# A change to a kernel

A Trainium2 kernel in raw Bass for eight cores. Each change is traced through the code before it is run; then its result is given, and at the end why.

## The inputs

From the reference program:

~~~python
D_MODEL = 1024
BATCH = 1
SEQ = 1024
DEPTH = 1
N_MIXERS = 2
N_CONV_LAYERS = (DEPTH + N_MIXERS - 1) // N_MIXERS
N_ATTN_LAYERS = DEPTH // N_MIXERS
CONV_KERNEL = 31
CONV_EXPAND = 2
HEAD_DIM = 128
HEADS_PER_GROUP = D_MODEL // HEAD_DIM
DILATED_GROUPS = ((128, 1), (512, 4), (2048, 16))
N_GROUPS = len(DILATED_GROUPS)
N_TOTAL_HEADS = N_GROUPS * HEADS_PER_GROUP
GROUP_WIDTH = HEADS_PER_GROUP * HEAD_DIM
QKV_WIDTH = N_GROUPS * 3 * GROUP_WIDTH
BLOCK = 128
ALIBI_MAX = 8.0
D_FF = 2816
FFN_KERNEL = 3
EPS = 1e-6
kernel_name = "hybrid_conformer_dilated_attn_convffn"
_drawn_inputs = setup_inputs
def setup_inputs(seed: int = 0) -> dict:
    key = jax.random.key(seed)
    ks = jax.random.split(key, 24)
    f32 = jnp.float32
    nrm = lambda k, shape, scale: jax.random.normal(k, shape, f32) * scale
    D, Lc, La = D_MODEL, N_CONV_LAYERS, N_ATTN_LAYERS
    return {
        "x": jax.random.normal(ks[0], (BATCH, SEQ, D), f32),
        "norm_mix": 1.0 + nrm(ks[1], (DEPTH, D), 0.02),
        "norm_ffn": 1.0 + nrm(ks[2], (DEPTH, D), 0.02),
        "cm_w_in": nrm(ks[3], (Lc, D, CONV_EXPAND * D), D ** -0.5),
        "cm_b_in": nrm(ks[4], (Lc, CONV_EXPAND * D), 0.02),
        "cm_dw": nrm(ks[5], (Lc, CONV_KERNEL, D), CONV_KERNEL ** -0.5),
        "cm_dw_b": nrm(ks[6], (Lc, D), 0.02),
        "cm_ln_g": 1.0 + nrm(ks[7], (Lc, D), 0.02),
        "cm_ln_b": nrm(ks[8], (Lc, D), 0.02),
        "cm_w_out": nrm(ks[9], (Lc, D, D), D ** -0.5),
        "cm_b_out": nrm(ks[10], (Lc, D), 0.02),
        "at_w_qkv": nrm(ks[11], (La, D, QKV_WIDTH), D ** -0.5),
        "at_q_norm": 1.0 + nrm(ks[12], (La, N_TOTAL_HEADS, HEAD_DIM), 0.02),
        "at_k_norm": 1.0 + nrm(ks[13], (La, N_TOTAL_HEADS, HEAD_DIM), 0.02),
        "at_w_out": nrm(ks[14], (La, GROUP_WIDTH, D), GROUP_WIDTH ** -0.5),
        "ff_w_up": nrm(ks[15], (DEPTH, D, 2 * D_FF), D ** -0.5),
        "ff_dw": nrm(ks[16], (DEPTH, FFN_KERNEL, 2 * D_FF), FFN_KERNEL ** -0.5),
        "ff_dw_b": nrm(ks[17], (DEPTH, 2 * D_FF), 0.02),
        "ff_w_down": nrm(ks[18], (DEPTH, D_FF, D), D_FF ** -0.5),
    }
def setup_inputs(seed=0):
    import zlib
    import numpy as np
    out = dict(_drawn_inputs(seed))
    spreads = {}
    factors = {'norm_mix': 4.163,
     'norm_ffn': 4.129,
     'cm_b_in': 4.276,
     'cm_ln_g': 4.179,
     'cm_ln_b': 5.058,
     'cm_b_out': 3.004,
     'ff_dw_b': 4.381,
     'cm_dw_b': 5.21}
    for name, (base, spread) in spreads.items():
        noise = np.random.default_rng([zlib.crc32(name.encode()), seed]).standard_normal(out[name].shape)
        drawn = base * np.exp(spread * noise) if base else spread * noise
        out[name] = __import__('jax').numpy.asarray(drawn.astype(out[name].dtype))
    for name, factor in factors.items():
        out[name] = (out[name] * factor).astype(out[name].dtype)
    return out
~~~

## The kernel

This version passes the check below. Parts that the changes do not touch are left out, as marked.

~~~python
from contextlib import ExitStack
import concourse.bass as bass
from concourse import mybir
F32 = mybir.dt.float32
F32R = mybir.dt.float32r
ALU = mybir.AluOpType
ACT = mybir.ActivationFunctionType
P = 128
EPS = 1e-6
CORES = 8
PE_TILE, PE_TAPS = 6, 23
def column_layout(KT, TAPS, NP, FFK):
    at, n = {}, 0
    for name, size in (("norm_mix", KT), ("norm_ffn", KT), ("b_in", 2 * KT), ("dw_b", KT), ("ln_g", KT), ("ln_b", KT),
                       ("b_out", KT), ("halo_mask", FFK - 1), ("dw", KT * TAPS), ("ff_dw", 2 * NP * FFK),
                       ("ff_dw_b", 2 * NP)):
        at[name] = n
        n += size
    return at, n
def conformer_ffn_core(nc, x, early_in, cols_in, diag_in, gate_in, value_in, w_in, w_out, w_up, w_down, out, TAPS, FFK):
    T, D = out.shape
    KT = D // P
    NP = w_up.shape[0]
    W = x.shape[2] * 2 // KT
    TC = T + FFK - 1
    PAD = TAPS - 1
    HALO = W - T
    assert HALO == PAD + FFK - 1 and T == P and KT == 8 and w_in.shape[0] == KT - 1
    at, NCOLS = column_layout(KT, TAPS, NP, FFK)
    EARLY = at["dw"]
    FIRST_TAPS = (18, 19, 18, 19, 18, 19, PE_TAPS, 20)
    DVE_TILES = tuple(c for c in range(KT) if c != PE_TILE)
    POOL_SUMS = [0]
    for taps in FIRST_TAPS:
        POOL_SUMS.append(POOL_SUMS[-1] + TAPS - taps - 1)
    PRODUCTS_BEFORE = (0, 6, 19, 31, 44, 56, 69, 77)
    SQUARES_AFTER = (83, 89)
    GLU_AT = {0: {16: 1}, 1: {15: 2}, 2: {13: 3}, 3: {11: 4}, 4: {8: 5}, 5: {6: 6}}
    JOIN_AT, JOIN_POOL_AT = 1, 5
    RING = 6
    RMS1_AFTER = 3
    LOAD_COLS, LOADS, KEEP_WARM, KEEP_WARM_CONV = 512, 9, 13, 9
    PACED_IN, PACE = 3, 4
    POOL_SCALED = (slice(4, 6), slice(6, 8))
    RESIDUALS_FIRST = 4
    SQUARES_FOLDED = {3: (1, 2, 3), 4: (4,), 5: (5,), 6: (6,)}
    SHIFT_TILES, SHIFT_AFTER = (0, 1, 2), 5
    SHIFT_PRODUCT = 66
    SHIFTED_LATE, SHIFT_AT = 5, (5, 11)
    STATS = (0, 1, 2, 3, 4, 5, 6, 7)
    BIG, SMALL = 8, 8
    CH = 1
    LAG = 2
    WD = LAG + 1
    NCH = KT // CH
    SUMMED = 2
    UNFOLDED = (4, 6)
    HALVES = (slice(0, KT // 2), slice(KT // 2, KT))
    B_GATE, B_A, B_STAT, B_PECONV = 0, 2, 7, 0
    B_IDLE = 5
    B_CONV = (4, 5)
    B_MEAN, B_VAR, B_RMS2 = 6, 7, 4
    B_OUT = (0, 1, 2, 3, 4, 5, 4, 5)
    B_DOWN = 6
    UP_BANKS = 6
    ctx = ExitStack()
    with ctx:
        def sb(name, shape, dt=F32):
            return ctx.enter_context(nc.sbuf_tensor(name, shape, dt))
        def sem(name):
            return ctx.enter_context(nc.semaphore(name))
        xT = sb("xT", [P, KT, W])
        sq = sb("sq", [P, KT, W])
        xg = sb("xg", [P, KT, W])
        first_tile = sb("first_tile", [P, 2, W])
        hT = sb("hT", [P, KT, W])
        uT = sb("uT", [P, KT, W])
        vT = sb("vT", [P, KT, TC])
        zT = sb("zT", [P, KT, TC])
        x2T = sb("x2T", [P, KT, TC])
        std = sb("std", [P, W])
        rstd = sb("rstd", [P, W])
        sig = sb("sig", [P, 2, W])
        prods = sb("prods", [P, RING, TC])
        pool_acc = sb("pool_acc", [P, 2, TC])
        pool_sum = sb("pool_sum", [P, 2, TC])
        pe_part = sb("pe_part", [P, TC])
        neg_shift = sb("neg_shift", [P, TC])
        off_sq = sb("off_sq", [P, TC])
        var = sb("var", [P, TC])
        cols = sb("cols", [P, NCOLS])
        ones = sb("ones", [P, P])
        ident = sb("ident", [P, P])
        counts = sb("counts", [P, LOAD_COLS], mybir.dt.int32)
        spread = sb("spread", [P, LOAD_COLS], F32R)
        zeros = sb("zeros", [P, W])
        eps = sb("eps", [P, 1])
        unread = sb("unread", [P, 1])
        diag = sb("diag", [P, PE_TAPS, P])
        big = sb("big", [P, BIG, 2, KT, P])
        small = sb("small", [P, SMALL, D])
        wd_hi = sb("wd_hi", [P, WD, D], F32R)
        wd_lo = sb("wd_lo", [P, WD, D], F32R)
        y_g = sb("y_g", [P, 2, T])
        y_v = sb("y_v", [P, 2, T])
# ... lines 106 to 110 left out
        ps = ctx.enter_context(nc.psum_tensor("ps", [P, 8, 512], F32))
        def col(name, n=0):
            o = at[name] + n
            return cols[:, o:o + 1]
        def tap_col(c, j):
            return col("dw", c * TAPS + j)
        x_loaded = [sem(f"x_loaded{n}") for n in range(2)]
        cols_loaded, taps_loaded, stored = sem("cols_loaded"), sem("taps_loaded"), sem("stored")
        gate0_loaded = [sem(f"gate0_loaded{n}") for n in range(2)]
        big_loaded = [sem(f"big_loaded{n}") for n in range(BIG)]
        small_loaded = [sem(f"small_loaded{n}") for n in range(SMALL)]
        zeros_ready = sem("zeros_ready")
        ones_ready, ident_zero, ident_ready = sem("ones_ready"), sem("ident_zero"), sem("ident_ready")
        diag_loaded = sem("diag_loaded")
        counts_ready, spread_ready = sem("counts_ready"), sem("spread_ready")
        x_squared = sem("x_squared")
        x_folded, rms1_summed, std1_ready, rstd1_ready, h1_ready, h1_pool_ready = (
            sem("x_folded"), sem("rms1_summed"), sem("std1_ready"), sem("rstd1_ready"), sem("h1_ready"),
            sem("h1_pool_ready"))
        xg_ready, first_scaled = sem("xg_ready"), sem("first_scaled")
        gate_done, a_done, sig_raw, sig_ready, glu_ready = (
            sem("gate_done"), sem("a_done"), sem("sig_raw"), sem("sig_ready"), sem("glu_ready"))
        dve_tap = [sem("dve_tap_even"), sem("dve_tap_odd")]
        dve_conv, dve_joined, product_ready, pool_tap, pe_conv, pe_conv_out = (
            sem("dve_conv"), sem("dve_joined"), sem("product_ready"), sem("pool_tap"), sem("pe_conv"),
            sem("pe_conv_out"))
        shift_summed, shift_ready, shifted, part_shifted, v_squared, off_ready, squares_ready = (
            sem("shift_summed"), sem("shift_ready"), sem("shifted"), sem("part_shifted"), sem("v_squared"),
            sem("off_ready"), sem("squares_ready"))
        off_squared, centred, var_ready, std_ready, rstd_ready, scaled, z_ready = (
            sem("off_squared"), sem("centred"), sem("var_ready"), sem("std_ready"),
            sem("rstd_ready"), sem("scaled"), sem("z_ready"))
        out_done, x2_ready, x2_squared, x2_folded, rms2_summed, std2_ready, rstd2_raw, rstd2_ready, h2_ready = (
            sem("out_done"), sem("x2_ready"), sem("x2_squared"), sem("x2_folded"), sem("rms2_summed"),
            sem("std2_ready"), sem("rstd2_raw"), sem("rstd2_ready"), sem("h2_ready"))
# ... lines 146 to 150 left out
            sem("silu_ready"), sem("act_ready"), sem("act_hi_ready"), sem("act_lo_ready"), sem("wd_hi_ready"),
            sem("wd_lo_ready"), sem("down_done"))
        summed = [sem(f"summed{n}") for n in range(2)]
        out_ready = [sem(f"out_ready{n}") for n in range(2)]
        def conv_slot(n, e):
            return ps[:, B_CONV[n % 2], e * 256:e * 256 + TC]
        shifted_ready, squared = {PE_TILE: (pe_conv_out, 1)}, {}
        for n, c in enumerate(DVE_TILES):
            shifted_ready[c] = (shifted, 1) if c < SHIFTED_LATE else (dve_conv, n + 1)
        for c in range(KT):
            squared[c] = max(c - SHIFTED_LATE + 2, 1)
        def up_tile(p, half):
            return first_tile[:, half, 0:TC] if p == 0 else ps[:, (2 * p + half) % UP_BANKS, 0:TC]
        block = ctx.enter_context(nc.Block())
        @block.sync
        def _(sp):
            def load_big(n, src):
                sp.dma_start(big[:, n % BIG].rearrange("p g k c -> p (g k c)"), src).then_inc(big_loaded[n % BIG], 16)
            def load_small(n, src):
                sp.dma_start(small[:, n % SMALL], src).then_inc(small_loaded[n % SMALL], 16)
            for n, k in enumerate(HALVES):
                sp.dma_start(xT[:, k, :].rearrange("p k w -> p (k w)"), x[n]).then_inc(x_loaded[n], 16)
            sp.dma_start(big[:, 0, 0, HALVES[1]].rearrange("p k c -> p (k c)"), gate_in[1]).then_inc(gate0_loaded[1], 16)
            sp.dma_start(big[:, 0, 1].rearrange("p k c -> p (k c)"), value_in).then_inc(big_loaded[0], 16)
            sp.dma_start(cols[:, EARLY:], cols_in).then_inc(taps_loaded, 16)
            for c in range(1, KT):
                load_big(c, w_in[c - 1])
            sp.dma_start(diag[:, :, :].rearrange("p j c -> p (j c)"), diag_in).then_inc(diag_loaded, 16)
            for m in range(KT):
                load_small(m, w_out[m])
            for p in range(BIG):
                sp.wait_ge(a_done, p + 1)
                load_big(KT + p, w_up[p])
            for p in range(SMALL):
                sp.wait_ge(out_done, p + 1)
                load_small(KT + p, w_down[p])
            for p in range(NP - SMALL):
                if p + BIG < NP:
                    sp.wait_ge(up_v, p + 1)
                    load_big(KT + BIG + p, w_up[p + BIG])
                sp.wait_ge(wd_lo_ready, p + 1)
                load_small(KT + SMALL + p, w_down[p + SMALL])
            sp.wait_ge(out_ready[0], 1)
            sp.dma_start(out[:, 0:D // 2], out_sb[:, 0:D // 2]).then_inc(stored, 16)
            sp.wait_ge(stored, 2 * 16)
        @block.gpsimd
        def _(pool):
            g = nc.gpsimd
            g.iota(counts[:, :], pattern=[[7919, LOAD_COLS]], base=-4194304, channel_multiplier=40503).then_inc(counts_ready, 1)
            g.memset(ones[:, :], 1.0 / D).then_inc(ones_ready, 1)
            g.memset(eps[:, :], EPS).then_inc(ones_ready, 1)
            g.memset(ident[:, :], 0.0).then_inc(ident_zero, 1)
            g.memset(zeros[:, :], 0.0).then_inc(zeros_ready, 1)
            pool.wait_ge(ident_zero, 1)
            g.affine_select(out=ident[:, :], in_=ident[:, :], compare_op=ALU.not_equal, fill=1.0, base=0,
                            pattern=[[-1, P]], channel_multiplier=1).then_inc(ident_ready, 1)
            pool.wait_ge(xg_ready, KT)
            pool.wait_ge(rstd1_ready, 1)
            for tiles in POOL_SCALED:
                g.tensor_tensor(hT[:, tiles, :], xg[:, tiles, :], rstd[:, :].unsqueeze(1).broadcast_to([P, 2, W]),
                                ALU.mult).then_inc(h1_pool_ready, 1)
            number = 0
            for c in range(KT):
                count = TAPS - FIRST_TAPS[c]
                for i in range(2, count + 1):
                    pool.wait_ge(product_ready, number + min(i + 1, count))
                    summed_so_far = POOL_SUMS[c] + (i - 2 if i == count else max(i - 3, 0))
                    if summed_so_far:
                        pool.wait_ge(pool_tap, summed_so_far)
                    acc = pool_acc[:, i % 2, :]
                    if i < count:
                        before = prods[:, (number + i - 2) % RING, :] if i < 4 else acc
                        ins = g.tensor_tensor(acc, before, prods[:, (number + i) % RING, :], ALU.add)
                    else:
                        n = DVE_TILES.index(c) if c != PE_TILE else 0
                        if n >= 2:
                            pool.wait_ge(dve_conv, n - 1)
                        dst = pe_part[:, :] if c == PE_TILE else pool_sum[:, n % 2, :]
                        ins = g.tensor_tensor(dst, pool_acc[:, 0, :], pool_acc[:, 1, :], ALU.add)
                    ins.then_inc(pool_tap, 1)
                number += count
                if c == PE_TILE:
                    pool.wait_ge(shift_ready, 1)
                    pool.wait_ge(pool_tap, POOL_SUMS[c + 1])
                    g.tensor_tensor(pe_part[:, :], pe_part[:, :], neg_shift[:, :], ALU.add).then_inc(part_shifted, 1)
            pool.wait_ge(h2_ready, KT)
            for p in range(NP):
                pool.wait_ge(wd_hi_ready, p + 1)
                g.tensor_tensor(wd_lo[:, p % WD, :], small[:, p % SMALL, :], wd_hi[:, p % WD, :].bitcast(F32),
                                ALU.subtract).then_inc(wd_lo_ready, 1)
        @block.scalar
        def _(a):
# ... lines 243 to 246 left out
            def load_table(func):
                s.activation(unread[:, :], eps[:, :], func)
# ... lines 249 to 251 left out
            for k in range(KT):
                if k == KT // 2:
                    a.wait_ge(x_loaded[1], 16)
                s.activation(xg[:, k, :], xT[:, k, :], ACT.Copy, scale=col("norm_mix", k)).then_inc(xg_ready, 1)
            a.wait_ge(rms1_summed, 1)
            s.activation(std[:, :], ps[:, B_STAT, 0:W], ACT.Sqrt, bias=eps[:, :]).then_inc(std1_ready, 1)
            load_table(ACT.Sigmoid)
            def sigmoid(c):
# ... lines 260 to 270 left out
                s.activation(sig[:, c % 2, 0:HALO], sig[:, c % 2, 0:HALO], ACT.Copy,
                             scale=col("halo_mask")).then_inc(sig_ready, 1)
            products = [(c, i) for c in range(KT) for i in range(TAPS - FIRST_TAPS[c])]
            def product(number):
                c, i = products[number]
                j = FIRST_TAPS[c] + i
                if i == 0:
                    a.wait_ge(glu_ready, c + 1)
                if number >= RING:
                    m, k = products[number - RING]
                    a.wait_ge(pool_tap, POOL_SUMS[m] + (k - 1 if k >= 2 else k + 1))
                s.activation(prods[:, number % RING, :], uT[:, c, j:j + TC], ACT.Copy,
                             scale=tap_col(c, j)).then_inc(product_ready, 1)
            def shift():
                a.wait_ge(shift_summed, 1)
                s.activation(neg_shift[:, :], ps[:, B_MEAN, 0:TC], ACT.Copy,
                             scale=-KT / len(SHIFT_TILES)).then_inc(shift_ready, 1)
            def square(first, end):
                a.wait_ge(*shifted_ready[end - 1])
                s.activation(sq[:, first:end, 0:TC], vT[:, first:end, :], ACT.Square).then_inc(v_squared, 1)
            a.wait_ge(taps_loaded, 16)
            ends = PRODUCTS_BEFORE[1:] + (len(products),)
            for c in range(KT):
                sigmoid(c)
                for number in range(PRODUCTS_BEFORE[c], ends[c]):
                    product(number)
                    if number == SHIFT_PRODUCT:
                        shift()
                    if number == SQUARES_AFTER[0]:
                        square(0, SHIFTED_LATE)
                    if number == SQUARES_AFTER[1]:
                        square(SHIFTED_LATE, SHIFTED_LATE + 1)
            load_table(ACT.Sqrt)
            for c in range(SHIFTED_LATE + 1, KT):
                if c == PE_TILE:
                    a.wait_ge(pe_conv, 1)
                    s.activation(vT[:, c, :], ps[:, B_PECONV, 0:TC], ACT.Identity, bias=col("dw_b", c)).then_inc(pe_conv_out, 1)
                square(c, c + 1)
            a.wait_ge(off_ready, 1)
            s.activation(off_sq[:, :], ps[:, B_MEAN, 0:TC], ACT.Square).then_inc(off_squared, 1)
            a.wait_ge(var_ready, 1)
            s.activation(std[:, 0:TC], var[:, :], ACT.Sqrt, bias=eps[:, :]).then_inc(std_ready, 1)
            for k in range(KT):
                a.wait_ge(scaled, k // CH + 1)
                s.activation(zT[:, k, :], vT[:, k, :], ACT.Silu, scale=col("ln_g", k),
                             bias=col("ln_b", k)).then_inc(z_ready, 1)
            load_table(ACT.Sqrt)
            for m in range(KT):
                a.wait_ge(x2_ready, m + 1)
                s.activation(sq[:, m, 0:TC], x2T[:, m, :], ACT.Square).then_inc(x2_squared, 1)
                s.activation(xg[:, m, 0:TC], x2T[:, m, :], ACT.Copy, scale=col("norm_ffn", m)).then_inc(x2g_ready, 1)
            a.wait_ge(rms2_summed, 1)
            s.activation(std[:, 0:TC], ps[:, B_RMS2, 0:TC], ACT.Sqrt, bias=eps[:, :]).then_inc(std2_ready, 1)
            def split_down(p):
                a.wait_ge(small_loaded[p % SMALL], 16 * (p // SMALL + 2))
                if p >= WD:
                    a.wait_ge(down_done, p - WD + 1)
                s.activation(wd_hi[:, p % WD, :], small[:, p % SMALL, :], ACT.Copy).then_inc(wd_hi_ready, 1)
            for p in range(NP):
                split_down(p)
                for half, y, done, first in ((0, y_g, up_g, g_first), (1, y_v, up_v, v_first)):
                    f = p + half * NP
                    if p == 0:
                        a.wait_ge(first_up_ready, half + 1)
                    else:
                        a.wait_ge(done, p + 1)
                    if p >= 2:
                        a.wait_ge(act_ready, p - 1)
                    s.activation(y[:, p % 2, :], up_tile(p, half)[:, FFK - 1:], ACT.Identity,
                                 scale=col("ff_dw", (FFK - 1) * 2 * NP + f), bias=col("ff_dw_b", f)).then_inc(first, 1)
                a.wait_ge(g_taps, p + 1)
                s.activation(silu_g[:, p % 2, :], y_g[:, p % 2, :], ACT.Silu).then_inc(silu_ready, 1)
                a.wait_ge(act_ready, p + 1)
                if p > LAG:
                    a.wait_ge(down_done, p - LAG)
                s.activation(act_hi[:, p % (LAG + 1), :], act[:, p % 2, :], ACT.Copy).then_inc(act_hi_ready, 1)
            a.wait_ge(summed[1], 1)
            s.activation(out_sb[:, D // 2:], ps[:, B_DOWN + 1, :], ACT.Copy).then_inc(out_ready[1], 1)
            a.wait_ge(out_ready[1], 1)
            a.dma_start(out[:, D // 2:], out_sb[:, D // 2:]).then_inc(stored, 16)
        @block.vector
        def _(dve):
            v = nc.vector
            dve.wait_ge(counts_ready, 1)
            v.tensor_scalar(spread[:, :], counts[:, :], 0.6180339, None, ALU.mult).then_inc(spread_ready, 1)
            def square(tiles):
                v.tensor_tensor(sq[:, tiles, :], xT[:, tiles, :], xT[:, tiles, :], ALU.mult).then_inc(x_squared, 1)
            dve.wait_ge(x_loaded[0], 16)
            square(HALVES[0])
            dve.wait_ge(x_squared, 1)
            v.tensor_tensor(sq[:, 0:SUMMED, :], sq[:, 0:SUMMED, :], sq[:, SUMMED:2 * SUMMED, :],
                            ALU.add).then_inc(x_folded, 1)
            dve.wait_ge(x_loaded[1], 16)
            for k in UNFOLDED:
                square(slice(k, k + 2))
            def scale_first(half, bank, done):
                dve.wait_ge(done, 1)
                v.tensor_tensor(first_tile[:, half, :], ps[:, bank, 0:W], rstd[:, :],
                                ALU.mult).then_inc(first_scaled, 1)
            def scale_x(tiles):
                v.tensor_tensor(hT[:, tiles, :], xg[:, tiles, :], rstd[:, :].unsqueeze(1).broadcast_to([P, KT // 2, W]),
                                ALU.mult).then_inc(h1_ready, 1)
            def glu(c):
                dve.wait_ge(sig_ready, c + 1)
                if c == 0:
                    dve.wait_ge(first_scaled, 2)
                    value = first_tile[:, 1, :]
                else:
                    dve.wait_ge(a_done, c + 1)
                    value = ps[:, B_A + c % 2, 0:W]
                v.scalar_tensor_tensor(out=uT[:, c, :], in0=value, scalar=col("b_in", c),
                                       in1=sig[:, c % 2, :], op0=ALU.add, op1=ALU.mult).then_inc(glu_ready, 1)
            next_glu = [0]
            def glu_up_to(c):
                while next_glu[0] <= c:
                    glu(next_glu[0])
                    next_glu[0] += 1
# ... lines 388 to 396 left out
            def join(n, ends):
                c = DVE_TILES[n]
                for e in range(2):
                    dve.wait_ge(dve_tap[e], ends[e])
                other = conv_slot(n, FIRST_TAPS[c] % 2)
                v.tensor_tensor(vT[:, c, :], vT[:, c, :], other, ALU.add).then_inc(dve_joined, 1)
            def join_pool(n):
                c = DVE_TILES[n]
                dve.wait_ge(dve_joined, n + 1)
                dve.wait_ge(pool_tap, POOL_SUMS[c + 1])
                v.tensor_tensor(vT[:, c, :], vT[:, c, :], pool_sum[:, n % 2, :], ALU.add).then_inc(dve_conv, 1)
# ... lines 408 to 422 left out
                        ins = v.tensor_scalar(acc, src, w, col("dw_b", c), ALU.mult, ALU.add)
# ... lines 424 to 449 left out
            def over_tiles(ap, width=TC):
                return ap.unsqueeze(1).broadcast_to([P, CH, width])
# ... lines 452 to 508 left out
        def _(pe):
            mm = nc.tensor.matmul
            def keep_busy(times):
                for n in range(times):
                    mm(ps[:, B_IDLE, 0:LOAD_COLS], spread[:, 0:P], spread[:, :], start=True, stop=True)
            def rest(bank, width):
                mm(ps[:, bank, 0:width], zeros[:, 0:P], zeros[:, 0:width], start=False, stop=False)
            pe.wait_ge(spread_ready, 1)
            keep_busy(LOADS)
            pe.wait_ge(zeros_ready, 1)
# ... lines 519 to 522 left out
            def rms1():
                for n, first in enumerate(UNFOLDED):
                    pe.wait_ge(x_squared, n + 2)
                    for k in (first, first + 1):
                        ins = mm(ps[:, B_STAT, 0:W], ones[:, :], sq[:, k, :], start=False, stop=(k == KT - 1))
                ins.then_inc(rms1_summed, 1)
            for c in range(KT):
                for half, bank, signal in ((0, B_GATE, gate_done), (1, B_A, a_done)):
                    if c or half:
                        pe.wait_ge(big_loaded[c], 16)
                    if c >= 2:
                        pe.wait_ge(glu_ready, c - 1)
                    for k in range(KT):
                        if c == half == 0:
                            pe.wait_ge(gate0_loaded[k * 2 // KT], 16)
# ... lines 538 to 546 left out
                        if c == half == 0 and k == RMS1_AFTER:
                            rms1()
                    ins.then_inc(signal, 1)
                if c == SHIFT_AFTER:
                    pe.wait_ge(dve_conv, len(SHIFT_TILES))
                    for k in SHIFT_TILES:
                        ins = mm(ps[:, B_MEAN, 0:TC], ones[:, :], vT[:, k, :], start=(k == SHIFT_TILES[0]),
                                 stop=(k == SHIFT_TILES[-1]))
                    ins.then_inc(shift_summed, 1)
            def stats():
                for c in STATS:
                    start, stop = c == STATS[0], c == STATS[-1]
                    if c == PE_TILE:
                        keep_busy(KEEP_WARM_CONV)
                    if c not in SHIFT_TILES:
                        pe.wait_ge(*shifted_ready[c])
                        off = mm(ps[:, B_MEAN, 0:TC], ones[:, :], vT[:, c, :], start=(c == off_tiles[0]), stop=stop)
                    pe.wait_ge(v_squared, squared[c])
                    squares = mm(ps[:, B_VAR, 0:TC], ones[:, :], sq[:, c, 0:TC], start=start, stop=stop)
                    if stop:
                        off.then_inc(off_ready, 1)
                        squares.then_inc(squares_ready, 1)
            off_tiles = [c for c in STATS if c not in SHIFT_TILES]
            pe.wait_ge(diag_loaded, 16)
            pe.wait_ge(glu_ready, PE_TILE + 1)
            for j in range(PE_TAPS):
                mm(ps[:, B_PECONV, 0:TC], diag[:, j, :], uT[:, PE_TILE, j:j + TC], start=(j == 0), stop=False)
            pe.wait_ge(ident_ready, 1)
            pe.wait_ge(part_shifted, 1)
            mm(ps[:, B_PECONV, 0:TC], ident[:, :], pe_part[:, :], start=False, stop=True).then_inc(pe_conv, 1)
            pe.wait_ge(shift_ready, 1)
            stats()
            keep_busy(KEEP_WARM)
            def out_tile(m, k):
                ins = mm(ps[:, B_OUT[m], 0:TC], small[:, m, k * P:(k + 1) * P], zT[:, k, :],
                         start=(k == 0), stop=(k == KT - 1))
                if k == KT - 1:
                    ins.then_inc(out_done, 1)
            for m in range(KT):
                pe.wait_ge(small_loaded[m], 16)
# ... lines 587 to 595 left out
            def residual(tiles):
                for k in tiles:
                    pe.wait_ge(x2_ready, k + 1)
                    n = k * P % 512
                    mm(ps[:, B_DOWN + k * P // 512, n:n + P], x2T[:, k, FFK - 1:], ident[:, :], start=(n == 0), stop=False,
                       is_transpose=True, skip_group_check=True)
# ... lines 602 to 642 left out
def kernel(x, norm_mix, norm_ffn, cm_w_in, cm_b_in, cm_dw, cm_dw_b, cm_ln_g, cm_ln_b, cm_w_out, cm_b_out,
# ... lines 644 to 648 left out
    taps, ffk, ff = cm_dw.shape[1], ff_dw.shape[1], ff_w_down.shape[1]
# ... lines 650 to 652 left out
    def columns(vec):
        return np.asarray(vec).reshape(-1, P).T
    w_in = np.asarray(cm_w_in)[0].reshape(kt, P, 2, kt, P)[:, :, ::-1].transpose(3, 1, 2, 0, 4).reshape(kt, P, -1)
    w_out = np.asarray(cm_w_out)[0].reshape(kt, P, kt, P).transpose(2, 1, 0, 3).reshape(kt, P, -1)
    w_up = np.asarray(ff_w_up)[0].reshape(kt, P, 2, npair, P).transpose(3, 1, 2, 0, 4).reshape(npair, P, -1)
    w_down = np.asarray(ff_w_down)[0].reshape(npair, P, d)
    gate, value = w_in[0][:, :d].reshape(P, 2, d // 2).transpose(1, 0, 2), w_in[0][:, d:]
    dw = np.asarray(cm_dw)[0].reshape(taps, kt, P).transpose(2, 1, 0)
    diag = np.zeros((P, PE_TAPS, P), np.float32)
    diag[np.arange(P), :, np.arange(P)] = dw[:, PE_TILE, :PE_TAPS]
    shared = {k: np.ascontiguousarray(v) for k, v in
              (("diag", diag.reshape(P, -1)), ("gate", gate), ("value", value), ("w_in", w_in[1:]), ("w_out", w_out), ("w_up", w_up), ("w_down", w_down))}
    x_padded = np.concatenate([np.zeros((halo, d), np.float32), np.asarray(x)[0]], axis=0)
    in_maps = []
    for core in range(CORES):
        mask = np.full((P, ffk - 1), 0.0 if core == 0 else 1.0, np.float32)
        table = np.concatenate(
            [columns(norm_mix), columns(norm_ffn), columns(cm_b_in), columns(cm_dw_b), columns(cm_ln_g),
# ... lines 671 to 677 left out
    aps = {k: nc.dram_tensor(f"in_{k}", v.shape, F32, kind="ExternalInput").ap() for k, v in arrays.items()}
    out = nc.dram_tensor("out", (t, d), F32, kind="ExternalOutput").ap()
# ... lines 680 to 684 left out
~~~

## The check

Each version is built for the chip and then run in the instruction-level simulator with its race detector on. The run must end, and the outputs must be finite and agree with the reference within bounds. A version can fail by a data race, a semaphore race, a deadlock, NaN or inf, wrong values, a read of memory that it has not written, or a refusal by the build. The simulator fills memory that was never written with NaN and refuses most reads of bytes that still belong to an earlier tile.

## Change 1, to the kernel above

~~~diff
--- before.py
+++ after.py
@@ -8,7 +8,8 @@
 P = 128
 EPS = 1e-6
 CORES = 8
-PE_TILE, PE_TAPS = 6, 23
+PE_TILES = (6, 7)
+SHIFTS, GROUP = 4, 32
 def column_layout(KT, TAPS, NP, FFK):
     at, n = {}, 0
     for name, size in (("norm_mix", KT), ("norm_ffn", KT), ("b_in", 2 * KT), ("dw_b", KT), ("ln_g", KT), ("ln_b", KT),
@@ -28,25 +29,31 @@
     assert HALO == PAD + FFK - 1 and T == P and KT == 8 and w_in.shape[0] == KT - 1
     at, NCOLS = column_layout(KT, TAPS, NP, FFK)
     EARLY = at["dw"]
-    FIRST_TAPS = (18, 19, 18, 19, 18, 19, PE_TAPS, 20)
-    DVE_TILES = tuple(c for c in range(KT) if c != PE_TILE)
+    ROUNDS = -(-TAPS // SHIFTS)
+    GROUPS = P // GROUP
+    SPAN = TC + SHIFTS * (ROUNDS - 1)
+    assert SPAN + SHIFTS - 1 == W + 1
+    FIRST_TAPS = (18, 18, 18, 18, 18, 18, TAPS, TAPS)
+    DVE_TILES = tuple(c for c in range(KT) if c not in PE_TILES)
     POOL_SUMS = [0]
     for taps in FIRST_TAPS:
-        POOL_SUMS.append(POOL_SUMS[-1] + TAPS - taps - 1)
-    PRODUCTS_BEFORE = (0, 6, 19, 31, 44, 56, 69, 77)
-    SQUARES_AFTER = (83, 89)
-    GLU_AT = {0: {16: 1}, 1: {15: 2}, 2: {13: 3}, 3: {11: 4}, 4: {8: 5}, 5: {6: 6}}
+        POOL_SUMS.append(POOL_SUMS[-1] + max(TAPS - taps - 1, 0))
+    PRODUCTS_BEFORE = (0, 5, 15, 25, 35, 45, 55, 66)
+    SQUARES_AFTER = (62, 74)
+    SQUARED_LATE = (4, 5, 6, 7)
+    COPIES_AFTER = (70, 77)
+    GLU_AT = {0: {16: 1}, 1: {15: 2}, 2: {11: 3}, 3: {7: 4}, 4: {4: 5}, 5: {3: 6, 11: 7}}
     JOIN_AT, JOIN_POOL_AT = 1, 5
     RING = 6
     RMS1_AFTER = 3
-    LOAD_COLS, LOADS, KEEP_WARM, KEEP_WARM_CONV = 512, 9, 13, 9
+    LOAD_COLS, LOADS, KEEP_WARM = 512, 9, 13
     PACED_IN, PACE = 3, 4
     POOL_SCALED = (slice(4, 6), slice(6, 8))
     RESIDUALS_FIRST = 4
     SQUARES_FOLDED = {3: (1, 2, 3), 4: (4,), 5: (5,), 6: (6,)}
-    SHIFT_TILES, SHIFT_AFTER = (0, 1, 2), 5
-    SHIFT_PRODUCT = 66
-    SHIFTED_LATE, SHIFT_AT = 5, (5, 11)
+    SHIFT_TILES, SHIFT_AFTER = (0, 1, 2), 4
+    SHIFT_PRODUCT = 46
+    SHIFTED_LATE, SHIFT_AT = 4, (4, 11)
     STATS = (0, 1, 2, 3, 4, 5, 6, 7)
     BIG, SMALL = 8, 8
     CH = 1
@@ -56,7 +63,8 @@
     SUMMED = 2
     UNFOLDED = (4, 6)
     HALVES = (slice(0, KT // 2), slice(KT // 2, KT))
-    B_GATE, B_A, B_STAT, B_PECONV = 0, 2, 7, 0
+    B_GATE, B_A, B_STAT, B_PECONV = 0, 2, 7, (0, 2)
+    B_SPREAD = 6
     B_IDLE = 5
     B_CONV = (4, 5)
     B_MEAN, B_VAR, B_RMS2 = 6, 7, 4
@@ -74,7 +82,7 @@
         xg = sb("xg", [P, KT, W])
         first_tile = sb("first_tile", [P, 2, W])
         hT = sb("hT", [P, KT, W])
-        uT = sb("uT", [P, KT, W])
+        uT = sb("uT", [P, KT, W + 1])
         vT = sb("vT", [P, KT, TC])
         zT = sb("zT", [P, KT, TC])
         x2T = sb("x2T", [P, KT, TC])
@@ -84,19 +92,19 @@
         prods = sb("prods", [P, RING, TC])
         pool_acc = sb("pool_acc", [P, 2, TC])
         pool_sum = sb("pool_sum", [P, 2, TC])
-        pe_part = sb("pe_part", [P, TC])
+        shifts = sb("shifts", [P, len(PE_TILES), GROUPS, SPAN])
         neg_shift = sb("neg_shift", [P, TC])
         off_sq = sb("off_sq", [P, TC])
         var = sb("var", [P, TC])
         cols = sb("cols", [P, NCOLS])
         ones = sb("ones", [P, P])
         ident = sb("ident", [P, P])
-        counts = sb("counts", [P, LOAD_COLS], mybir.dt.int32)
         spread = sb("spread", [P, LOAD_COLS], F32R)
         zeros = sb("zeros", [P, W])
         eps = sb("eps", [P, 1])
         unread = sb("unread", [P, 1])
-        diag = sb("diag", [P, PE_TAPS, P])
+        diag = sb("diag", [P, len(PE_TILES), ROUNDS * GROUPS * GROUP])
+        counts = diag[:, 0, 0:LOAD_COLS].bitcast(mybir.dt.int32)
         big = sb("big", [P, BIG, 2, KT, P])
         small = sb("small", [P, SMALL, D])
         wd_hi = sb("wd_hi", [P, WD, D], F32R)
@@ -121,7 +129,7 @@
         small_loaded = [sem(f"small_loaded{n}") for n in range(SMALL)]
         zeros_ready = sem("zeros_ready")
         ones_ready, ident_zero, ident_ready = sem("ones_ready"), sem("ident_zero"), sem("ident_ready")
-        diag_loaded = sem("diag_loaded")
+        diag_loaded = [sem(f"diag_loaded{n}") for n in range(len(PE_TILES))]
         counts_ready, spread_ready = sem("counts_ready"), sem("spread_ready")
         x_squared = sem("x_squared")
         x_folded, rms1_summed, std1_ready, rstd1_ready, h1_ready, h1_pool_ready = (
@@ -134,9 +142,9 @@
         dve_conv, dve_joined, product_ready, pool_tap, pe_conv, pe_conv_out = (
             sem("dve_conv"), sem("dve_joined"), sem("product_ready"), sem("pool_tap"), sem("pe_conv"),
             sem("pe_conv_out"))
-        shift_summed, shift_ready, shifted, part_shifted, v_squared, off_ready, squares_ready = (
-            sem("shift_summed"), sem("shift_ready"), sem("shifted"), sem("part_shifted"), sem("v_squared"),
-            sem("off_ready"), sem("squares_ready"))
+        shift_summed, shift_ready, shifted, v_squared, off_ready, squares_ready, edge_ready, spread_out, copied = (
+            sem("shift_summed"), sem("shift_ready"), sem("shifted"), sem("v_squared"),
+            sem("off_ready"), sem("squares_ready"), sem("edge_ready"), sem("spread_out"), sem("copied"))
         off_squared, centred, var_ready, std_ready, rstd_ready, scaled, z_ready = (
             sem("off_squared"), sem("centred"), sem("var_ready"), sem("std_ready"),
             sem("rstd_ready"), sem("scaled"), sem("z_ready"))
@@ -154,11 +162,12 @@
         out_ready = [sem(f"out_ready{n}") for n in range(2)]
         def conv_slot(n, e):
             return ps[:, B_CONV[n % 2], e * 256:e * 256 + TC]
-        shifted_ready, squared = {PE_TILE: (pe_conv_out, 1)}, {}
+        shifted_ready = {c: (pe_conv_out, n + 1) for n, c in enumerate(PE_TILES)}
         for n, c in enumerate(DVE_TILES):
             shifted_ready[c] = (shifted, 1) if c < SHIFTED_LATE else (dve_conv, n + 1)
-        for c in range(KT):
-            squared[c] = max(c - SHIFTED_LATE + 2, 1)
+        squared = {c: 1 for c in range(SHIFTED_LATE)}
+        for n, c in enumerate(SQUARED_LATE):
+            squared[c] = n + 2
         def up_tile(p, half):
             return first_tile[:, half, 0:TC] if p == 0 else ps[:, (2 * p + half) % UP_BANKS, 0:TC]
         block = ctx.enter_context(nc.Block())
@@ -175,7 +184,9 @@
             sp.dma_start(cols[:, EARLY:], cols_in).then_inc(taps_loaded, 16)
             for c in range(1, KT):
                 load_big(c, w_in[c - 1])
-            sp.dma_start(diag[:, :, :].rearrange("p j c -> p (j c)"), diag_in).then_inc(diag_loaded, 16)
+            sp.wait_ge(spread_ready, 1)
+            for n in range(len(PE_TILES)):
+                sp.dma_start(diag[:, n], diag_in[n]).then_inc(diag_loaded[n], 16)
             for m in range(KT):
                 load_small(m, w_out[m])
             for p in range(BIG):
@@ -196,11 +207,13 @@
         @block.gpsimd
         def _(pool):
             g = nc.gpsimd
-            g.iota(counts[:, :], pattern=[[7919, LOAD_COLS]], base=-4194304, channel_multiplier=40503).then_inc(counts_ready, 1)
+            g.iota(counts, pattern=[[7919, LOAD_COLS]], base=-4194304, channel_multiplier=40503).then_inc(counts_ready, 1)
             g.memset(ones[:, :], 1.0 / D).then_inc(ones_ready, 1)
             g.memset(eps[:, :], EPS).then_inc(ones_ready, 1)
             g.memset(ident[:, :], 0.0).then_inc(ident_zero, 1)
             g.memset(zeros[:, :], 0.0).then_inc(zeros_ready, 1)
+            for c in PE_TILES:
+                g.memset(uT[:, c, W:], 0.0).then_inc(edge_ready, 1)
             pool.wait_ge(ident_zero, 1)
             g.affine_select(out=ident[:, :], in_=ident[:, :], compare_op=ALU.not_equal, fill=1.0, base=0,
                             pattern=[[-1, P]], channel_multiplier=1).then_inc(ident_ready, 1)
@@ -222,17 +235,13 @@
                         before = prods[:, (number + i - 2) % RING, :] if i < 4 else acc
                         ins = g.tensor_tensor(acc, before, prods[:, (number + i) % RING, :], ALU.add)
                     else:
-                        n = DVE_TILES.index(c) if c != PE_TILE else 0
+                        n = DVE_TILES.index(c)
                         if n >= 2:
                             pool.wait_ge(dve_conv, n - 1)
-                        dst = pe_part[:, :] if c == PE_TILE else pool_sum[:, n % 2, :]
+                        dst = pool_sum[:, n % 2, :]
                         ins = g.tensor_tensor(dst, pool_acc[:, 0, :], pool_acc[:, 1, :], ALU.add)
                     ins.then_inc(pool_tap, 1)
                 number += count
-                if c == PE_TILE:
-                    pool.wait_ge(shift_ready, 1)
-                    pool.wait_ge(pool_tap, POOL_SUMS[c + 1])
-                    g.tensor_tensor(pe_part[:, :], pe_part[:, :], neg_shift[:, :], ALU.add).then_inc(part_shifted, 1)
             pool.wait_ge(h2_ready, KT)
             for p in range(NP):
                 pool.wait_ge(wd_hi_ready, p + 1)
@@ -288,6 +297,15 @@
             def square(first, end):
                 a.wait_ge(*shifted_ready[end - 1])
                 s.activation(sq[:, first:end, 0:TC], vT[:, first:end, :], ACT.Square).then_inc(v_squared, 1)
+            def pe_out(c):
+                n = PE_TILES.index(c)
+                a.wait_ge(pe_conv, n + 1)
+                s.activation(vT[:, c, :], ps[:, B_PECONV[n], 0:TC], ACT.Identity,
+                             bias=col("dw_b", c)).then_inc(pe_conv_out, 1)
+            def copy_shifts(n):
+                a.wait_ge(spread_out, n + 1)
+                s.activation(shifts[:, n].rearrange("p (b g) t -> p b (g t)", b=2), ps[:, B_SPREAD:B_SPREAD + 2, 0:GROUPS // 2 * SPAN],
+                             ACT.Copy).then_inc(copied, 1)
             a.wait_ge(taps_loaded, 16)
             ends = PRODUCTS_BEFORE[1:] + (len(products),)
             for c in range(KT):
@@ -299,12 +317,13 @@
                     if number == SQUARES_AFTER[0]:
                         square(0, SHIFTED_LATE)
                     if number == SQUARES_AFTER[1]:
-                        square(SHIFTED_LATE, SHIFTED_LATE + 1)
+                        square(SQUARED_LATE[0], SQUARED_LATE[0] + 1)
+                    if number in COPIES_AFTER:
+                        copy_shifts(COPIES_AFTER.index(number))
             load_table(ACT.Sqrt)
-            for c in range(SHIFTED_LATE + 1, KT):
-                if c == PE_TILE:
-                    a.wait_ge(pe_conv, 1)
-                    s.activation(vT[:, c, :], ps[:, B_PECONV, 0:TC], ACT.Identity, bias=col("dw_b", c)).then_inc(pe_conv_out, 1)
+            for c in SQUARED_LATE[1:]:
+                if c in PE_TILES:
+                    pe_out(c)
                 square(c, c + 1)
             a.wait_ge(off_ready, 1)
             s.activation(off_sq[:, :], ps[:, B_MEAN, 0:TC], ACT.Square).then_inc(off_squared, 1)
@@ -352,7 +371,7 @@
         def _(dve):
             v = nc.vector
             dve.wait_ge(counts_ready, 1)
-            v.tensor_scalar(spread[:, :], counts[:, :], 0.6180339, None, ALU.mult).then_inc(spread_ready, 1)
+            v.tensor_scalar(spread[:, :], counts, 0.6180339, None, ALU.mult).then_inc(spread_ready, 1)
             def square(tiles):
                 v.tensor_tensor(sq[:, tiles, :], xT[:, tiles, :], xT[:, tiles, :], ALU.mult).then_inc(x_squared, 1)
             dve.wait_ge(x_loaded[0], 16)
@@ -378,7 +397,7 @@
                 else:
                     dve.wait_ge(a_done, c + 1)
                     value = ps[:, B_A + c % 2, 0:W]
-                v.scalar_tensor_tensor(out=uT[:, c, :], in0=value, scalar=col("b_in", c),
+                v.scalar_tensor_tensor(out=uT[:, c, 0:W], in0=value, scalar=col("b_in", c),
                                        in1=sig[:, c % 2, :], op0=ALU.add, op1=ALU.mult).then_inc(glu_ready, 1)
             next_glu = [0]
             def glu_up_to(c):
@@ -526,8 +545,41 @@
                     for k in (first, first + 1):
                         ins = mm(ps[:, B_STAT, 0:W], ones[:, :], sq[:, k, :], start=False, stop=(k == KT - 1))
                 ins.then_inc(rms1_summed, 1)
+            def spread_shifts(n):
+                c = PE_TILES[n]
+                if n == 0:
+                    pe.wait_ge(ident_ready, 1)
+                    pe.wait_ge(edge_ready, len(PE_TILES))
+                else:
+                    pe.wait_ge(copied, n)
+                pe.wait_ge(glu_ready, c + 1)
+                for g in range(GROUPS):
+                    for s in range(SHIFTS):
+                        to = slice(s * GROUP, (s + 1) * GROUP)
+                        b, first = B_SPREAD + g // 2, g % 2 * SPAN
+                        ins = mm(ps[to, b, first:first + SPAN], ident[:, g * GROUP:(g + 1) * GROUP], uT[:, c, s:s + SPAN],
+                                 start=True, stop=True, skip_group_check=True)
+                ins.then_inc(spread_out, 1)
+            def convolve(n, rounds):
+                bank = B_PECONV[n]
+                if rounds[0] == 0:
+                    pe.wait_ge(diag_loaded[n], 16)
+                    pe.wait_ge(shift_ready, 1)
+                    mm(ps[:, bank, 0:TC], ident[:, :], neg_shift[:, :], start=True, stop=False,
+                       skip_group_check=True)
+                    pe.wait_ge(copied, n + 1)
+                for q in rounds:
+                    for g in range(GROUPS):
+                        to, m = slice(g * GROUP, (g + 1) * GROUP), (q * GROUPS + g) * GROUP
+                        ins = mm(ps[to, bank, 0:TC], diag[:, n, m:m + GROUP],
+                                 shifts[:, n, g, q * SHIFTS:q * SHIFTS + TC], start=False, stop=(q == ROUNDS - 1),
+                                 skip_group_check=True)
+                if rounds[-1] == ROUNDS - 1:
+                    ins.then_inc(pe_conv, 1)
             for c in range(KT):
                 for half, bank, signal in ((0, B_GATE, gate_done), (1, B_A, a_done)):
+                    if c == KT - 1 and half:
+                        spread_shifts(0)
                     if c or half:
                         pe.wait_ge(big_loaded[c], 16)
                     if c >= 2:
@@ -556,8 +608,6 @@
             def stats():
                 for c in STATS:
                     start, stop = c == STATS[0], c == STATS[-1]
-                    if c == PE_TILE:
-                        keep_busy(KEEP_WARM_CONV)
                     if c not in SHIFT_TILES:
                         pe.wait_ge(*shifted_ready[c])
                         off = mm(ps[:, B_MEAN, 0:TC], ones[:, :], vT[:, c, :], start=(c == off_tiles[0]), stop=stop)
@@ -567,14 +617,10 @@
                         off.then_inc(off_ready, 1)
                         squares.then_inc(squares_ready, 1)
             off_tiles = [c for c in STATS if c not in SHIFT_TILES]
-            pe.wait_ge(diag_loaded, 16)
-            pe.wait_ge(glu_ready, PE_TILE + 1)
-            for j in range(PE_TAPS):
-                mm(ps[:, B_PECONV, 0:TC], diag[:, j, :], uT[:, PE_TILE, j:j + TC], start=(j == 0), stop=False)
-            pe.wait_ge(ident_ready, 1)
-            pe.wait_ge(part_shifted, 1)
-            mm(ps[:, B_PECONV, 0:TC], ident[:, :], pe_part[:, :], start=False, stop=True).then_inc(pe_conv, 1)
-            pe.wait_ge(shift_ready, 1)
+            convolve(0, range(ROUNDS // 2))
+            spread_shifts(1)
+            convolve(0, range(ROUNDS // 2, ROUNDS))
+            convolve(1, range(ROUNDS))
             stats()
             keep_busy(KEEP_WARM)
             def out_tile(m, k):
@@ -658,10 +704,14 @@
     w_down = np.asarray(ff_w_down)[0].reshape(npair, P, d)
     gate, value = w_in[0][:, :d].reshape(P, 2, d // 2).transpose(1, 0, 2), w_in[0][:, d:]
     dw = np.asarray(cm_dw)[0].reshape(taps, kt, P).transpose(2, 1, 0)
-    diag = np.zeros((P, PE_TAPS, P), np.float32)
-    diag[np.arange(P), :, np.arange(P)] = dw[:, PE_TILE, :PE_TAPS]
+    rounds = -(-taps // SHIFTS)
+    diag = np.zeros((len(PE_TILES), SHIFTS, GROUP, rounds, P // GROUP, GROUP), np.float32)
+    row = np.arange(GROUP)
+    for n, c in enumerate(PE_TILES):
+        for j in range(taps):
+            diag[n, j % SHIFTS, row, j // SHIFTS, :, row] = dw[:, c, j].reshape(-1, GROUP).T
     shared = {k: np.ascontiguousarray(v) for k, v in
-              (("diag", diag.reshape(P, -1)), ("gate", gate), ("value", value), ("w_in", w_in[1:]), ("w_out", w_out), ("w_up", w_up), ("w_down", w_down))}
+              (("diag", diag.reshape(len(PE_TILES), P, -1)), ("gate", gate), ("value", value), ("w_in", w_in[1:]), ("w_out", w_out), ("w_up", w_up), ("w_down", w_down))}
     x_padded = np.concatenate([np.zeros((halo, d), np.float32), np.asarray(x)[0]], axis=0)
     in_maps = []
     for core in range(CORES):
~~~

### Trace

1. Hunks in order.
- Constants: `PE_TILES = (6, 7)`; TAPS 31, TC 130, W 160, so ROUNDS 8, GROUPS 4, SPAN 130+28 = 158.
- FIRST_TAPS, PRODUCTS_BEFORE, GLU_AT and the SHIFT and SQUARE constants are rescheduled.
- Banks: B_PECONV (0, 2), B_SPREAD 6 (and 7).
- SBUF: uT gains a column, `shifts` replaces pe_part, diag is [P, 2, 1024], counts becomes a bitcast of diag.
- Semaphores: diag_loaded is split; edge_ready, spread_out, copied are new; part_shifted goes.
- shifted_ready and squared are rebuilt.
- SP: wait on spread_ready, then two diag loads.
- Pool: memset of the edge column; the pe_part sums go.
- ACT: pe_out, copy_shifts.
- DVE: reads counts, writes uT[..., 0:W].
- PE: spread_shifts, convolve; stats loses its keep_busy.
- Host: new diag layout.

2. Space. Per partition: pe_part −520, counts −2048, diag 11776 to 8192 (−3584), shifts +2·4·158·4 = +5056, uT +8·4 = +32. The net is −1064 bytes, so there is no pressure. The assert gives 158+3 = 161 = W+1, which holds.

3. Counts aliased with diag: can the diag load overwrite counts while they are read? Pool writes counts and increments counts_ready; DVE waits for it, reads counts and increments spread_ready on completion. SP issues the diag DMA only after `sp.wait_ge(spread_ready, 1)`. The seven earlier big loads carry no wait, so SP reaches that line, and spread_ready depends only on Pool and DVE start-up work. The bitcast keeps 4-byte elements, 512 of the 1024 columns. No gap remains.

4. spread_shifts values. `ident[:, g*32:(g+1)*32]` is [128, 32] and `uT[:, c, s:s+158]` is [128, 158]; the output at partitions 32s..32s+31 holds channels 32g+i at time t+s. First trip g=0, s=0: bank 6, columns 0:158. Middle trip g=1, s=2: bank 6, partitions 64:96, columns 158:316. Last trip g=3, s=3: bank 7, partitions 96:128, columns 158:316, reading uT columns 3..160. Column 160 is written by `g.memset(uT[:, c, W:], 0.0)`, and PE waits `edge_ready` 2. Columns 0:160 come from glu, with `pe.wait_ge(glu_ready, c + 1)`.
Each start=True clears bits over its bank × quadrant. The Trainium skill's PSUM page says data is kept, and nothing here accumulates, so group 0 survives group 1. Output starts 0/32/64/96 are legal column tiles by the TensorE page; whether the builder infers a 96 start unaided is not visible.

5. Who else uses banks 6 and 7 when spread_shifts(0) runs? Bank 6 holds the shift sum (B_MEAN), read by ACT in shift(). spread_shifts(0) has no wait on shift_ready. Is the overwrite ordered? It waits glu_ready 7, from glu(6) on DVE, which needs sig_ready 7. ACT runs product 46 (in 45..54) and shift() before sigmoid(6), and ACT is strict FIFO. DVE's own shift is set by SHIFT_AT (4, 11), ahead of glu(6) at (5, 3); its wait line is left out. The printed FIFO chain already orders it. Bank 7's B_STAT was read for std1 long before. spread_shifts(1) waits `copied` 1, so ACT has left both banks, and stats() follows convolve(1), which waits `copied` 2.

6. copy_shifts operands. Input is ps[:, 6:8, 0:316], output shifts[:, n] viewed as [128, 2, 316]; shapes agree, and all four quadrants of both banks were written. ACT may read PSUM, and the skill's advanced page allows one instruction across several banks. The output is fp32 SBUF.

7. convolve values. First matmul: ident × neg_shift with start=True writes all 128 partitions, columns 0:130, after shift_ready. The rest use start=False on 32-partition quadrants whose bits are all set, so they add. q=0, g=0: m=0, shifts 0:130. q=4, g=2: m=(16+2)·32=576, shifts 16:146. q=7, g=3: m=992..1024, shifts 28:158, both exactly at their ends. The term is tap 4q+s at time t. Host: `diag[n, j % 4, row, j // 4, :, row]` puts the advanced dimension first, shape (32, 4), against `.reshape(-1, 32).T`, also (32, 4). Partition s·32+row, column (q·4+g)·32+row: this matches m. Tap 31 is left at zero and meets finite uT or the zero column.

8. Are banks 0 and 2 free? Bank 0's last gate is c=6, read by sigmoid(6); bank 2's last value is c=6, read by glu(6). glu_ready 7 has been passed in spread_shifts(0). Gate 7 and value 7 use banks 1 and 3. Splitting convolve(0) around spread_shifts(1) touches only banks 6 and 7 in between. Output tile 0 reuses bank 0 after stats(), which waits pe_conv_out 1 and 2, so pe_out has read both.

9. ACT and Pool counts. Six tiles of 13 products give 78; POOL_SUMS is 0, 12, ..., 72, 72, 72. For a PE tile count is 0, `range(2, 1)` is empty, and DVE_TILES.index is never reached. Count 13: i=2..12 alternate accumulators, i=13 adds both; 12 increments. Product 6 waits (0,0): pool_tap 1, when slot 0 is read. Last product 77 waits for (5,6): 60+5 = 65, exactly its consumption.
v_squared: square(0,4) at 62 gives 1, tile 4 at 74 gives 2, tiles 5, 6, 7 give 3, 4, 5; `squared` says the same.

10. Deadlock around the new schedule. PE after c=4 waits dve_conv 3, given by join_pool(2) at DVE tile 3, tap 5, which needs products through 38; ACT has passed sigmoid(4) at 35 and can run to 44 with glu_ready 4 from (2, 11). sigmoid(5) before 45 needs gate 5, after that PE wait: available. Product 46's shift needs the same sum. Product 52 needs glu(4) at (3, 7), fed by a_done 5, already signalled. Square after 62 needs shifted at (4, 11), which needs shift_ready from 46 and pool tile 3, products through 51.
sigmoid(7) before 66 needs gate 7, whose bank wait is glu_ready 6 from (4, 4). spread_shifts(0) needs glu(6) at (5, 3), and sig_ready 7 precedes product 55. glu(7) at (5, 11) needs a_done 8, which comes after the spread without waiting for copied.
Square after 74 needs dve_conv 5 at (5, 5): products through 64. Copy after 77 needs spread_out 2, which needs copied 1 (after 70), diag and glu 7. No cycle appears.

11. Removed waits. part_shifted and the pe_part sum go together; the shift enters tiles 6 and 7 through PSUM, and pe_out adds dw_b. ident_ready is now waited in spread_shifts(0), before every later ident use. keep_busy only wrote bank 5. stats still waits (pe_conv_out, n+1) for tiles 6 and 7.

12. Left-out parts. DVE tap, join and late-shift lines, sigmoid, and the kernel's argument plumbing are partly unseen; a stale PE_TILE there cannot be ruled out, and nothing rests on it. All FIRST_TAPS even was already used for tile 0.

13. Weighing. Shapes, values, bank reuse and waits all close. The riskiest new access is the spread into bank 6 over the shift sum, closed by `pe.wait_ge(glu_ready, c + 1)` through sig_ready and ACT's order after shift(). The remaining doubt is builder treatment of 32-column fp32 tiles and unseen DVE lines. The forecast is a pass.

Verdict before the run: it passes the check (chance of passing: 80 in 100).

### Result

The version passed the check. It also gave the right result on a Trainium2 chip.

## Why change 1 passed

A near version failed with a data race:

~~~text
PsumBankConflict: PSUM bank conflict (core 0): PE WRITE(ps) and the earlier Activation READ(ps) both use PSUM bank 1, partitions 0-31, and nothing orders them: the earlier instruction is Activation instruction #96 and engine PE is only synchronized with Activation instructions through #83.
Prior Instruction I-638 : ACT Activation wait:S[glu_ready]>=6 out=[dt.float32@sig_set+160:[[320, 128], [1, 160]]] in=[dt.float32@ps_set+512:[[4096, 128], [1, 160]], dt.float32@cols_set+31:[[490, 128], [1, 1]], 1, 0] func=ActivationFunctionType.Sigmoid  update:S[sig_raw]++1
[cut]
~~~

From that version to this one (the hunks that bear on the fault; one other is left out):

~~~diff
--- before.py
+++ after.py
@@ -64,6 +64,6 @@
     UNFOLDED = (4, 6)
     HALVES = (slice(0, KT // 2), slice(KT // 2, KT))
-    B_GATE, B_A, B_STAT, B_PECONV = 0, 2, 7, ((6, 256), (0, 0))
-    SPREAD_AT = (160, 320)
+    B_GATE, B_A, B_STAT, B_PECONV = 0, 2, 7, (0, 2)
+    B_SPREAD = 6
     B_IDLE = 5
     B_CONV = (4, 5)
@@ -301,10 +301,10 @@
                 n = PE_TILES.index(c)
                 a.wait_ge(pe_conv, n + 1)
-                bank, at_col = B_PECONV[n]
-                s.activation(vT[:, c, :], ps[:, bank, at_col:at_col + TC], ACT.Identity,
+                s.activation(vT[:, c, :], ps[:, B_PECONV[n], 0:TC], ACT.Identity,
                              bias=col("dw_b", c)).then_inc(pe_conv_out, 1)
             def copy_shifts(n):
                 a.wait_ge(spread_out, n + 1)
-                s.activation(shifts[:, n], ps[:, 0:GROUPS, SPREAD_AT[n]:SPREAD_AT[n] + SPAN], ACT.Copy).then_inc(copied, 1)
+                s.activation(shifts[:, n].rearrange("p (b g) t -> p b (g t)", b=2), ps[:, B_SPREAD:B_SPREAD + 2, 0:GROUPS // 2 * SPAN],
+                             ACT.Copy).then_inc(copied, 1)
             a.wait_ge(taps_loaded, 16)
             ends = PRODUCTS_BEFORE[1:] + (len(products),)
@@ -547,22 +547,24 @@
                 ins.then_inc(rms1_summed, 1)
             def spread_shifts(n):
-                c, first = PE_TILES[n], SPREAD_AT[n]
+                c = PE_TILES[n]
                 if n == 0:
                     pe.wait_ge(ident_ready, 1)
                     pe.wait_ge(edge_ready, len(PE_TILES))
+                else:
+                    pe.wait_ge(copied, n)
                 pe.wait_ge(glu_ready, c + 1)
-                for s in range(SHIFTS):
-                    to = slice(s * GROUP, (s + 1) * GROUP)
-                    for g in range(GROUPS):
-                        rows = slice(g * GROUP, (g + 1) * GROUP)
-                        ins = mm(ps[to, g, first:first + SPAN], ident[rows, rows], uT[rows, c, s:s + SPAN],
+                for g in range(GROUPS):
+                    for s in range(SHIFTS):
+                        to = slice(s * GROUP, (s + 1) * GROUP)
+                        b, first = B_SPREAD + g // 2, g % 2 * SPAN
+                        ins = mm(ps[to, b, first:first + SPAN], ident[:, g * GROUP:(g + 1) * GROUP], uT[:, c, s:s + SPAN],
                                  start=True, stop=True, skip_group_check=True)
                 ins.then_inc(spread_out, 1)
             def convolve(n, rounds):
-                bank, first = B_PECONV[n]
+                bank = B_PECONV[n]
                 if rounds[0] == 0:
                     pe.wait_ge(diag_loaded[n], 16)
                     pe.wait_ge(shift_ready, 1)
-                    mm(ps[:, bank, first:first + TC], ident[:, :], neg_shift[:, :], start=True, stop=False,
+                    mm(ps[:, bank, 0:TC], ident[:, :], neg_shift[:, :], start=True, stop=False,
                        skip_group_check=True)
                     pe.wait_ge(copied, n + 1)
~~~

The place most easily broken is the first spread, which PE issues between gate 7 and value 7. By then ACT has been waited for only through `pe.wait_ge(glu_ready, c + 1)`, that is glu_ready 7, so through sigmoid(6). sigmoid(7) may still be reading gate 7.

The near version wrote `ps[to, g, first:first + SPAN]`, banks 0 to 3. The message names the earlier read: a Sigmoid waiting `S[glu_ready]>=6`, with bias column 31 = 16 + 8 + 7, so sigmoid(7) on bank 1. PE was ordered with ACT only through #83, while the read is #96. The columns differed (160 on, against 0 to 159), but the message's rule, like the Trainium skill's PSUM page, goes by bank and quadrant.

The passing version writes `B_SPREAD + g // 2`, banks 6 and 7. On bank 6 the last printed ACT read before the spread is shift(), after product 46. sigmoid(6) comes before product 55, its sig_ready 7 gates glu(6), and glu_ready 7 gates the spread. Bank 7 was read for std1 long before. Both spreads share these banks; `pe.wait_ge(copied, n + 1)` in convolve(0) already keeps the second behind ACT's copy of the first, and the added `pe.wait_ge(copied, n)` only repeats it.

The trace in hindsight. Step 5 decided it: it followed glu_ready 7 back through sig_ready 7 to shift(), and step 8 placed gate 7 in bank 1, which neither the spread nor the convolution writes. One aside is false. Step 12 says "All FIRST_TAPS even"; only the six DVE tiles are, at 18, while the last two are TAPS = 31. Nothing rested on it. The other counts hold on recount, among them −1064 bytes, 78 products, and pool_tap 65 for product 77. Step 12 left the DVE and sigmoid lines unseen; step 4 left the 96 start to the builder. The build, the simulator run and the chip run settle both for this version.

To carry over. When matmuls gain a new PSUM destination between existing ones, list every bank's last access, read or write, on each other engine and check that the wait before the new write reaches that very access; disjoint columns of one bank and quadrant do not help.
